# Start-up of the tensor engine: the spare matmuls ahead of the first projection and the handshake on the first weight slots

A Trainium2 kernel in raw Bass, reviewed for correctness before it was run.

## The reference

~~~python
import math
import jax, jax.numpy as jnp
from jax import lax
import numpy as np
D_MODEL = 2048
BATCH = 1
SEQ = 256
DEPTH = 1
MEM_LEN = 256
EPS = 1e-6
NSA_HEADS = 8
NSA_KV_GROUPS = 2
NSA_HPG = NSA_HEADS // NSA_KV_GROUPS
HEAD_DIM = 128
CMP_BLOCK = 32
CMP_STRIDE = 16
CMP_HIDDEN = 256
SEL_BLOCK = 64
SEL_TOPK = 16
SEL_LOCAL = 2
FORCE_SCORE = 1e4
WINDOW = 512
WIN_QBLOCK = 128
SEL_QCHUNK = 32
RET_HEADS = 4
RET_QK_DIM = 128
RET_V_DIM = 256
RET_CHUNK = 128
MEM_HEADS = 4
MEM_HEAD_DIM = 256
REL_BUCKETS = 32
REL_MAX_DIST = 128
D_FF = 5632
CONV_WIDTH = 3
NSA_Q = NSA_HEADS * HEAD_DIM
NSA_KV = 3 * 2 * NSA_KV_GROUPS * HEAD_DIM
NSA_GATES = 3 * NSA_HEADS
RET_QK = RET_HEADS * RET_QK_DIM
RET_V = RET_HEADS * RET_V_DIM
MEM_Q = MEM_HEADS * MEM_HEAD_DIM
N_BRANCH = 3
BRANCH_GATES = N_BRANCH * D_MODEL
SPLITS = (NSA_Q, NSA_KV, NSA_GATES, RET_QK, RET_QK, RET_V, RET_V, MEM_Q, BRANCH_GATES)
IN_COLS = NSA_Q + NSA_KV + NSA_GATES + 2 * RET_QK + 2 * RET_V + MEM_Q + BRANCH_GATES
kernel_name = 'hybrid_nsa_retention_memory_block'
def rmsnorm(x, g):
    xf = x.astype(jnp.float32)
    y = xf * lax.rsqrt(jnp.mean(xf * xf, axis=-1, keepdims=True) + EPS)
    return (y * g.astype(jnp.float32)).astype(x.dtype)
def t5_bucket(rel):
    n = jnp.maximum(rel, 0)
    max_exact = REL_BUCKETS // 2
    nf = jnp.maximum(n, 1).astype(jnp.float32)
    large = max_exact + (jnp.log(nf / max_exact) / math.log(REL_MAX_DIST / max_exact)
                         * (REL_BUCKETS - max_exact)).astype(jnp.int32)
    large = jnp.minimum(large, REL_BUCKETS - 1)
    return jnp.where(n < max_exact, n, large)
def masked_softmax(s, mask):
    s = jnp.where(mask, s.astype(jnp.float32), -1e30)
    m = jnp.max(s, axis=-1, keepdims=True)
    p = jnp.where(mask, jnp.exp(s - m), 0.0)
    return p / jnp.maximum(jnp.sum(p, axis=-1, keepdims=True), 1e-30)
def nsa_attention(q, kv, gates, tbl, pe_k, w1_k, w2_k, pe_v, w1_v, w2_v):
    B, G, Hg, S, dh = q.shape
    scale = dh ** -0.5
    t_pos = jnp.arange(S)
    k_c, v_c = kv[0, 0], kv[0, 1]
    k_s, v_s = kv[1, 0], kv[1, 1]
    k_w, v_w = kv[2, 0], kv[2, 1]
    n_cmp = (S - CMP_BLOCK) // CMP_STRIDE + 1
    starts = jnp.arange(n_cmp) * CMP_STRIDE
    tok = starts[:, None] + jnp.arange(CMP_BLOCK)[None, :]
    def compress(t, pe, w1, w2):
        blocks = t[:, :, tok] + pe
        flat = blocks.reshape(B, G, n_cmp, CMP_BLOCK * dh)
        return jax.nn.silu(flat @ w1) @ w2
    kc = compress(k_c, pe_k, w1_k, w2_k)
    vc = compress(v_c, pe_v, w1_v, w2_v)
    rel_c = t_pos[:, None] - (starts + CMP_BLOCK - 1)[None, :]
    s_cmp = jnp.einsum('bghsd,bgnd->bghsn', q, kc) * scale + tbl[:, :, t5_bucket(rel_c)]
    p_cmp = masked_softmax(s_cmp, rel_c >= 0)
    o_cmp = jnp.einsum('bghsn,bgnd->bghsd', p_cmp.astype(vc.dtype), vc)
    n_sel = S // SEL_BLOCK
    top_k = min(SEL_TOPK, n_sel)
    blk_start = jnp.arange(n_sel) * SEL_BLOCK
    overlap = ((starts[:, None] < blk_start[None, :] + SEL_BLOCK)
               & (starts[:, None] + CMP_BLOCK > blk_start[None, :])).astype(jnp.float32)
    imp = jnp.einsum('bghsn,nj->bgsj', p_cmp, overlap)
    cur = (t_pos // SEL_BLOCK)[:, None]
    jb = jnp.arange(n_sel)[None, :]
    forced = (jb == 0) | ((cur - jb >= 0) & (cur - jb < SEL_LOCAL))
    imp = jnp.where(forced, FORCE_SCORE, imp)
    imp = jnp.where(jb <= cur, imp, -1.0)
    _, sel_idx = lax.top_k(imp, top_k)
    n_ch = S // SEL_QCHUNK
    L = top_k * SEL_BLOCK
    q_ch = jnp.moveaxis(q.reshape(B, G, Hg, n_ch, SEL_QCHUNK, dh), 3, 0)
    idx_ch = jnp.moveaxis(sel_idx.reshape(B, G, n_ch, SEL_QCHUNK, top_k), 2, 0)
    offs = jnp.arange(SEL_BLOCK)
    g_i = jnp.arange(G)[None, :, None, None, None]
    h_i = jnp.arange(Hg)[None, None, :, None, None]
    gather = jax.vmap(jax.vmap(lambda src, ix: src[ix]))
    def sel_chunk(args):
        qc, ic, c0 = args
        t = c0 * SEL_QCHUNK + jnp.arange(SEL_QCHUNK)
        pos = (ic[..., None] * SEL_BLOCK + offs).reshape(B, G, SEL_QCHUNK, L)
        ks = gather(k_s, pos)
        vs = gather(v_s, pos)
        rel = t[None, None, :, None] - pos
        bias = tbl[g_i, h_i, t5_bucket(rel)[:, :, None]]
        s = jnp.einsum('bghcd,bgcld->bghcl', qc, ks) * scale + bias
        p = masked_softmax(s, (rel >= 0)[:, :, None])
        return jnp.einsum('bghcl,bgcld->bghcd', p.astype(vs.dtype), vs)
    o_sel = lax.map(sel_chunk, (q_ch, idx_ch, jnp.arange(n_ch)))
    o_sel = jnp.moveaxis(o_sel, 0, 3).reshape(B, G, Hg, S, dh)
    nqb = S // WIN_QBLOCK
    span = WINDOW + WIN_QBLOCK
    kpad = jnp.pad(k_w, ((0, 0), (0, 0), (WINDOW, 0), (0, 0)))
    vpad = jnp.pad(v_w, ((0, 0), (0, 0), (WINDOW, 0), (0, 0)))
    q_wb = jnp.moveaxis(q.reshape(B, G, Hg, nqb, WIN_QBLOCK, dh), 3, 0)
    a = jnp.arange(WIN_QBLOCK)[:, None]
    c = jnp.arange(span)[None, :]
    rel_w = WINDOW + a - c
    bias_w = tbl[:, :, t5_bucket(rel_w)]
    band = (rel_w >= 0) & (rel_w < WINDOW)
    def win_block(args):
        qb, i = args
        kb = lax.dynamic_slice_in_dim(kpad, i * WIN_QBLOCK, span, axis=2)
        vb = lax.dynamic_slice_in_dim(vpad, i * WIN_QBLOCK, span, axis=2)
        valid = band & (i * WIN_QBLOCK - WINDOW + c >= 0)
        s = jnp.einsum('bghqd,bgkd->bghqk', qb, kb) * scale + bias_w
        p = masked_softmax(s, valid)
        return jnp.einsum('bghqk,bgkd->bghqd', p.astype(vb.dtype), vb)
    o_win = lax.map(win_block, (q_wb, jnp.arange(nqb)))
    o_win = jnp.moveaxis(o_win, 0, 3).reshape(B, G, Hg, S, dh)
    o = gates[0] * o_cmp + gates[1] * o_sel + gates[2] * o_win
    return o.transpose(0, 3, 1, 2, 4).reshape(B, S, G * Hg * dh)
def rotate_half(x, cos, sin):
    x1, x2 = jnp.split(x, 2, axis=-1)
    return jnp.concatenate([x1 * cos - x2 * sin, x2 * cos + x1 * sin], axis=-1)
def retention(q, k, v):
    B, H, S, dk = q.shape
    dv = v.shape[-1]
    q = q.astype(jnp.float32)
    k = k.astype(jnp.float32)
    v = v.astype(jnp.float32)
    theta = 1.0 / (10000.0 ** jnp.linspace(0.0, 1.0, dk // 2, dtype=jnp.float32))
    ang = jnp.arange(S, dtype=jnp.float32)[:, None] * theta[None, :]
    cos, sin = jnp.cos(ang), jnp.sin(ang)
    q = rotate_half(q, cos, sin)
    k = rotate_half(k, cos, sin) * (dk ** -0.5)
    gamma = 1.0 - jnp.exp2(-5.0 - jnp.arange(H, dtype=jnp.float32))
    log_g = jnp.log(gamma)
    C = RET_CHUNK
    n = S // C
    j = jnp.arange(C, dtype=jnp.float32)
    diff = j[:, None] - j[None, :]
    dmat = jnp.where(diff >= 0, jnp.exp(jnp.maximum(diff, 0.0)[None] * log_g[:, None, None]), 0.0)
    xi = jnp.exp((j + 1.0)[None, :] * log_g[:, None])
    zeta = jnp.exp((C - 1.0 - j)[None, :] * log_g[:, None])
    g_chunk = jnp.exp(C * log_g)
    def to_chunks(t):
        return jnp.moveaxis(t.reshape(B, H, n, C, t.shape[-1]), 2, 0)
    def step(R, inp):
        qi, ki, vi = inp
        inner = jnp.einsum('bhid,bhmd->bhim', qi, ki) * dmat
        o = (jnp.einsum('bhim,bhme->bhie', inner, vi)
             + jnp.einsum('bhid,bhde->bhie', qi, R) * xi[:, :, None])
        R = R * g_chunk[:, None, None] + jnp.einsum('bhmd,bhme->bhde', ki * zeta[:, :, None], vi)
        return R, o
    R0 = jnp.zeros((B, H, dk, dv), jnp.float32)
    _, o = lax.scan(step, R0, (to_chunks(q), to_chunks(k), to_chunks(v)))
    o = jnp.moveaxis(o, 0, 2).reshape(B, H, S, dv)
    mu = jnp.mean(o, axis=-1, keepdims=True)
    var = jnp.mean(jnp.square(o - mu), axis=-1, keepdims=True)
    o = (o - mu) * lax.rsqrt(var + EPS)
    return o.transpose(0, 2, 1, 3).reshape(B, S, H * dv)
def memory_attention(mq, mk, mv):
    scale = mq.shape[-1] ** -0.5
    s = jnp.einsum('bshd,bmhd->bhsm', mq, mk).astype(jnp.float32) * scale
    p = jax.nn.softmax(s, axis=-1)
    o = jnp.einsum('bhsm,bmhd->bshd', p.astype(mv.dtype), mv)
    return o.reshape(mq.shape[0], mq.shape[1], -1)
def causal_dwconv(u, w, b):
    S = u.shape[1]
    up = jnp.pad(u, ((0, 0), (CONV_WIDTH - 1, 0), (0, 0)))
    y = b
    for kk in range(CONV_WIDTH):
        y = y + w[kk] * up[:, kk:kk + S]
    return y
def setup_inputs(seed: int = 0) -> dict:
    key = jax.random.key(seed)
    ks = jax.random.split(key, 26)
    f32 = jnp.float32
    def nrm(k, shape, scale):
        return jax.random.normal(k, shape, f32) * scale
    def gain(k):
        return 1.0 + 0.05 * jax.random.normal(k, (DEPTH, D_MODEL), f32)
    flat_cmp = CMP_BLOCK * HEAD_DIM
    return {
        'x': nrm(ks[0], (BATCH, SEQ, D_MODEL), 1.0),
        'mem': nrm(ks[1], (BATCH, MEM_LEN, D_MODEL), 1.0),
        'w_in': nrm(ks[2], (DEPTH, D_MODEL, IN_COLS), D_MODEL ** -0.5),
        'cmp_pe_k': nrm(ks[3], (DEPTH, CMP_BLOCK, HEAD_DIM), 0.5),
        'cmp_w1_k': nrm(ks[4], (DEPTH, flat_cmp, CMP_HIDDEN), flat_cmp ** -0.5),
        'cmp_w2_k': nrm(ks[5], (DEPTH, CMP_HIDDEN, HEAD_DIM), CMP_HIDDEN ** -0.5),
        'cmp_pe_v': nrm(ks[6], (DEPTH, CMP_BLOCK, HEAD_DIM), 0.5),
        'cmp_w1_v': nrm(ks[7], (DEPTH, flat_cmp, CMP_HIDDEN), flat_cmp ** -0.5),
        'cmp_w2_v': nrm(ks[8], (DEPTH, CMP_HIDDEN, HEAD_DIM), CMP_HIDDEN ** -0.5),
        'rel_bias': nrm(ks[9], (REL_BUCKETS, NSA_HEADS), 0.5),
        'w_mem_kv': nrm(ks[10], (DEPTH, D_MODEL, 2 * MEM_Q), D_MODEL ** -0.5),
        'w_br_nsa': nrm(ks[11], (DEPTH, NSA_Q, D_MODEL), NSA_Q ** -0.5),
        'w_br_ret': nrm(ks[12], (DEPTH, RET_V, D_MODEL), RET_V ** -0.5),
        'w_br_mem': nrm(ks[13], (DEPTH, MEM_Q, D_MODEL), MEM_Q ** -0.5),
        'w_o': nrm(ks[14], (DEPTH, D_MODEL, D_MODEL), D_MODEL ** -0.5),
        'w_up': nrm(ks[15], (DEPTH, D_MODEL, 2 * D_FF), D_MODEL ** -0.5),
        'conv_w': nrm(ks[16], (DEPTH, CONV_WIDTH, 2 * D_FF), CONV_WIDTH ** -0.5),
        'conv_b': nrm(ks[17], (DEPTH, 2 * D_FF), 0.01),
        'w_down': nrm(ks[18], (DEPTH, D_FF, D_MODEL), D_FF ** -0.5),
        'g_pre_mix': gain(ks[19]),
        'g_post_mix': gain(ks[20]),
        'g_mem': gain(ks[21]),
        'g_pre_ffn': gain(ks[22]),
        'g_post_ffn': gain(ks[23]),
    }
def reference(x, mem, w_in, cmp_pe_k, cmp_w1_k, cmp_w2_k, cmp_pe_v, cmp_w1_v, cmp_w2_v,
              rel_bias, w_mem_kv, w_br_nsa, w_br_ret, w_br_mem, w_o, w_up, conv_w, conv_b,
              w_down, g_pre_mix, g_post_mix, g_mem, g_pre_ffn, g_post_ffn):
    B, S, D = x.shape
    M = mem.shape[1]
    G, Hg, dh = NSA_KV_GROUPS, NSA_HPG, HEAD_DIM
    pts = np.cumsum(np.array(SPLITS))[:-1].tolist()
    tbl = rel_bias.T.reshape(G, Hg, REL_BUCKETS)
    for l in range(DEPTH):
        h = rmsnorm(x, g_pre_mix[l])
        proj = h @ w_in[l]
        nq, nkv, ngate, rq, rk, rv, rg, mq, bg = jnp.split(proj, pts, axis=-1)
        q_a = nq.reshape(B, S, G, Hg, dh).transpose(0, 2, 3, 1, 4)
        kv_a = nkv.reshape(B, S, 3, 2, G, dh).transpose(2, 3, 0, 4, 1, 5)
        gate_a = jax.nn.sigmoid(ngate.reshape(B, S, 3, G, Hg)).transpose(2, 0, 3, 4, 1)[..., None]
        y_a = nsa_attention(q_a, kv_a, gate_a.astype(x.dtype), tbl,
                            cmp_pe_k[l], cmp_w1_k[l], cmp_w2_k[l],
                            cmp_pe_v[l], cmp_w1_v[l], cmp_w2_v[l])
        q_r = rq.reshape(B, S, RET_HEADS, RET_QK_DIM).transpose(0, 2, 1, 3)
        k_r = rk.reshape(B, S, RET_HEADS, RET_QK_DIM).transpose(0, 2, 1, 3)
        v_r = rv.reshape(B, S, RET_HEADS, RET_V_DIM).transpose(0, 2, 1, 3)
        y_b = (retention(q_r, k_r, v_r).astype(x.dtype) * jax.nn.silu(rg))
        mem_n = rmsnorm(mem, g_mem[l])
        mkv = (mem_n @ w_mem_kv[l]).reshape(B, M, 2, MEM_HEADS, MEM_HEAD_DIM)
        y_c = memory_attention(mq.reshape(B, S, MEM_HEADS, MEM_HEAD_DIM),
                               mkv[:, :, 0], mkv[:, :, 1])
        bgate = jax.nn.sigmoid(bg.reshape(B, S, N_BRANCH, D))
        merged = (bgate[:, :, 0] * (y_a @ w_br_nsa[l])
                  + bgate[:, :, 1] * (y_b @ w_br_ret[l])
                  + bgate[:, :, 2] * (y_c @ w_br_mem[l]))
        x = x + rmsnorm(merged @ w_o[l], g_post_mix[l])
        h2 = rmsnorm(x, g_pre_ffn[l])
        u = causal_dwconv(h2 @ w_up[l], conv_w[l], conv_b[l])
        u_gate, u_val = jnp.split(u, 2, axis=-1)
        f = (jax.nn.gelu(u_gate, approximate=True) * u_val) @ w_down[l]
        x = x + rmsnorm(f, g_post_ffn[l])
    return x
_drawn_inputs = setup_inputs
def setup_inputs(seed=0):
    import zlib
    import numpy as np
    out = dict(_drawn_inputs(seed))
    spreads = {}
    factors = {'conv_b': 7.031,
     'g_mem': 5.878,
     'cmp_pe_k': 8.0,
     'cmp_w1_k': 5.173,
     'cmp_w2_k': 5.051,
     'rel_bias': 3.609}
    for name, (base, spread) in spreads.items():
        noise = np.random.default_rng([zlib.crc32(name.encode()), seed]).standard_normal(out[name].shape)
        drawn = base * np.exp(spread * noise) if base else spread * noise
        out[name] = __import__('jax').numpy.asarray(drawn.astype(out[name].dtype))
    for name, factor in factors.items():
        out[name] = (out[name] * factor).astype(out[name].dtype)
    return out
~~~

## The kernel before

This version passed the check below.

Parts that the change does not touch are left out, as marked.

~~~python
import math
from contextlib import ExitStack
import numpy as np
import concourse.bass as bass
from concourse import mybir
F32 = mybir.dt.float32
F32R = mybir.dt.float32r
ACT = mybir.ActivationFunctionType
ALU = mybir.AluOpType
AX = mybir.AxisListType
P = 128
S = 256
D = 2048
KT = D // P
TT = S // P
GW = 256
CK = 4
EPS = 1e-6
HEADS, GROUPS, DH = 8, 2, 128
HPG = HEADS // GROUPS
COPIES = 128 // HEADS
CB, CS = 32, 16
NC = (S - CB) // CS + 1
NC0 = (P - CB) // CS + 1
RH, RDK = 4, 128
MH, MD = 4, 256
FF = 5632
BUCKETS, MAXD = 32, 128
MASKED = -1e30
REL = 384
STEPS = FF // 512
SPARE = 20
C_NQ = 0
C_KV = 1024
C_NG = C_KV + 1536
C_RQ = C_NG + 24
C_RK = C_RQ + 512
C_RV = C_RK + 512
C_RG = C_RV + 1024
C_MQ = C_RG + 1024
C_BG = C_MQ + 1024
PHASES = [("mq", 4, 4), ("mk", 4, 4), ("mv", 4, 2), ("ma", 4, 4), ("mix", 10, 6),
# ... lines 43 to 50 left out
MIXED = [("nq", 1), ("kv", 2), ("kv", 3), ("kv", 4)]
A_X, A_M = 0, 4096
A_MQ, A_MK, A_MV = 0, 2048, 4096
A_NQ = 6144
A_KC, A_VC, A_KS, A_VS, A_KW, A_VW = (8192 + 512 * n for n in range(6))
A_RQ, A_RK, A_RSW, A_RV, A_RG = 0, 1024, 2048, 4096, 6144
A_MERGED, A_GATE, A_SQ = 0, 8192, 8192
A_SMALL = 11264
NSA_P = [(768, NC0), (0, P), (P, P), (768 + NC0, NC), (2 * P, S), (2 * P + S, S)]
W_P, W_PT, W_CT, W_QS = 0, 792, 1560, 1816
W_MP, W_MPT, W_MS, W_MVS = 0, 512, 1024, 1536
W_QR, W_RT, W_IN, W_YB = 0, 512, 1024, 1408
W_RGT = 2048
W_RB, W_ROW = 1408, 1536
W_RD, W_ONE, W_RX, W_RM = 512, 896, 2304, 2048
W_SIG, W_HID, W_HT = 0, 0, 1024
W_Y, W_PROD, W_TMP = 0, 1024, 0
# ... lines 68 to 70 left out
A_U, A_UB = 8192, 9216
UP_PAIRS = ((0, 1), (6, 7))
OUT_PARTS = [(0, 0, 1024), (0, 1024, 1024), (1, 0, 512), (1, 512, 512), (1, 1024, 512), (1, 1536, 512)]
NSA_LINKS = 11
PAIRS = ((0, 1), (2, 7))
DOWN_PAIRS = ((2, 3), (4, 5))
MEM_PAIRS = ((0, 5), (1, 6), (4, 7))
KEY_PAIRS = ((0, 5), (1, 7))
LAST_BANKS = ((0, 1, 6, 7), (2, 3, 4, 5))
NSA_BEFORE, NSA_AFTER = (0, 1, 2), (3,)
# ... lines 81 to 97 left out
def build(nc, x, w_in, cmp_w1_k, cmp_w2_k, cmp_w1_v, cmp_w2_v, rel_bias,
# ... lines 99 to 101 left out
    with ctx:
        def sb(name, shape, dt=F32):
            return ctx.enter_context(nc.sbuf_tensor(name, shape, dt))
        def sem(name):
            return ctx.enter_context(nc.semaphore(name))
# ... lines 107 to 111 left out
        wraw = sb("wraw", [P, 4, CK, GW])
        whi, wlo = (sb(n, [P, 4, CK, GW], F32R) for n in ("whi", "wlo"))
        arena = sb("arena", [P, 12288])
        tables = sb("tables", [P, 2048])
# ... lines 116 to 130 left out
        ps = [ctx.enter_context(nc.psum_tensor(f"bank{i}", [P, 512], F32)) for i in range(8)]
# ... lines 132 to 141 left out
        s_gpost = sem("post_gain_in")
        s_half, s_neg, s_pad, s_one, s_spare = sem("half_const"), sem("masked_row"), sem("pads_zero"), sem("ones"), sem("spare_done")
        s_ssq, s_sq, s_var, s_rstd = sem("squares"), sem("group_squares"), sem("mean_square"), sem("rstd")
        s_fs, s_fold, s_col = sem("feature_squares"), sem("squares_folded"), sem("token_sums")
# ... lines 146 to 170 left out
        X = arena[:, A_X:A_X + 4096].rearrange("p (t n) -> p t n", t=TT)
        M = arena[:, A_M:A_M + 4096].rearrange("p (t n) -> p t n", t=TT)
        GP = tables[:, :]
# ... lines 174 to 193 left out
        WO_LAST, UP_FIRST, DN_LAST = Q0["wo"] + 7, Q0["up0"], Q0["dn"] + 1
# ... lines 195 to 338 left out
        def _(pool):
            nc.gpsimd.memset(half, -0.5).then_inc(s_half, 1)
            pool.wait_ge(s_half, 1)
            nc.gpsimd.memset(whi[:, 3].rearrange("p k n -> p (k n)")[:, 0:640].bitcast(F32), 1.0).then_inc(s_one, 1)
            pool.wait_ge(s_one, 1)
            nc.gpsimd.memset(ones, 1.0).then_inc(s_one, 1)
# ... lines 345 to 353 left out
            rstd(0)
            rstd(1)
            pool.wait_ge(s_scr, 16)
            for b in range(2):
                pool.wait_ge(evac[b], G0["mk"] // 2)
            nc.gpsimd.tensor_copy(work[:, W_MS:W_MS + 512], arena[:, A_MQ:A_MQ + 512]).then_inc(m_qst, 1)
            for b in range(2):
                pool.wait_ge(evac[b], G0["ma"] // 2)
            def values(m):
                pool.wait_ge(m_qst, m + 1)
                pool.wait_ge(m_o, m + 1)
                nc.gpsimd.tensor_copy(work[:, W_MVS:W_MVS + 512], arena[:, bass.ds(512 * m + A_MV, 512)]).then_inc(m_vst, 1)
            with pool.Fori(0, MH - 1) as m:
                values(m)
                pool.wait_ge(m_s, m + 1)
                pool.wait_ge(m_vst, m + 1)
                nc.gpsimd.tensor_copy(work[:, W_MS:W_MS + 512], arena[:, bass.ds(512 * m + (A_MQ + 512), 512)]).then_inc(m_qst, 1)
            values(MH - 1)
            pool.wait_ge(s_bkl, 2)
            for b in range(2):
                pool.wait_ge(evac[b], G0["mix"] // 2 + 1)
            with pool.Fori(0, HEADS) as h:
                pool.wait_ge(a_s, h + 1)
                nc.gpsimd.tensor_copy(work[:, W_QS:W_QS + S], arena[:, bass.ds(S * h + A_NQ, S)]).then_inc(a_st, 1)
            pool.wait_ge(s_tab2, 16)
            pool.wait_ge(a_o, HEADS)
            pool.wait_ge(s_swap, 32)
            def qk(src):
                return src.rearrange("p (a n) -> p a n", a=2)
            def rotate(r):
                qr, turned = work[:, W_QR:W_QR + 512], work[:, W_RT:W_RT + 512]
                nc.gpsimd.tensor_tensor(qk(qr), qk(arena[:, A_RQ:A_RQ + 2048])[:, :, bass.ds(S * r, S)], qk(tables[:, 0:512]),
                                        ALU.mult).then_inc(r_c, 1)
                nc.gpsimd.tensor_tensor(qk(turned), qk(arena[:, A_RSW:A_RSW + 2048])[:, :, bass.ds(S * r, S)], qk(tables[:, 512:1024]),
                                        ALU.mult).then_inc(r_c, 1)
                pool.wait_ge(r_c, 2 * r + 2)
                nc.gpsimd.tensor_tensor(qr, qr, turned, ALU.add).then_inc(r_q, 1)
            def head_rstd(r):
                pool.wait_ge(r_v, r + 1)
                nc.gpsimd.tensor_tensor(st[:, 44:46], st[:, 42:44], half.to_broadcast([P, 2]), ALU.pow).then_inc(r_rs, 1)
            rotate(0)
            with pool.Fori(0, RH - 1) as r:
                pool.wait_ge(r_q, r + 1)
                pool.wait_ge(r_i, r + 1)
                rotate(r + 1)
                head_rstd(r)
            head_rstd(RH - 1)
            def half_rstd(n, at):
                pool.wait_ge(s_var, n + 1)
                nc.gpsimd.tensor_tensor(st[:, at + 4:at + 5], st[:, at + 2:at + 3], half, ALU.pow).then_inc(s_rstd, 1)
            nc.gpsimd.memset(work[:, W_ONE2:W_ONE2 + P], 1.0).then_inc(s_one2, 1)
            half_rstd(2, 0)
            half_rstd(3, 1)
            half_rstd(4, 6)
            half_rstd(5, 7)
            pool.wait_ge(pe_done, 4 * Q0["ffn"] + 4)
            nc.gpsimd.memset(arena[:, A_M:A_M + 4096], 0.0).then_inc(s_f0, 1)
            half_rstd(6, 0)
            half_rstd(7, 1)
        @block.scalar
        def _(act):
            def hi(q, c):
                act.wait_ge(loaded[c], 16 * q + 16)
                if isinstance(q, int) and q == WO_LAST:
                    act.wait_ge(pe_done, 4 * Q0["wo"])
                    nc.scalar.activation(held(0, c), wraw[:, c].rearrange("p k n -> p (k n)"), ACT.Copy).then_inc(hi_done, 1)
                    return
                if isinstance(q, int) and q == DN_LAST:
                    nc.scalar.activation(kept(0, c), wraw[:, c].rearrange("p k n -> p (k n)"), ACT.Copy).then_inc(hi_done, 1)
                    return
                if isinstance(q, int) and q == UP_FIRST:
                    act.wait_ge(pe_done, 4 * (q - 1) + (c - 3))
                elif not (isinstance(q, int) and q == 0):
                    act.wait_ge(pe_done, 4 * q + (c - 3))
                nc.scalar.activation(whi[:, c], wraw[:, c], ACT.Copy).then_inc(hi_done, 1)
            def ahead(q, chunks=range(4)):
                for c in chunks:
                    hi(q + 1, c)
            def plain(q0, trips):
                with act.Fori(0, trips) as i:
                    for j in range(2):
                        ahead(2 * i + (q0 + j))
            def square(n, c):
                if n:
                    act.wait_ge(s_col, n)
                nc.scalar.activation(squared(c), by_feature(n)[:, 4 * c:4 * c + 4, :].rearrange("p k s -> p (k s)"), ACT.Square).then_inc(s_fs, 1)
            def tiles_hi(dst, n, c):
                act.wait_ge((s_xt, s_mt_in)[n][c], 16)
                for p in range(2):
                    for k in (4 * c + 2 * p, 4 * c + 2 * p + 1):
                        e = nc.scalar.activation(dst[:, k, :], by_feature(n)[:, k, :], ACT.Copy,
                                                 scale=gain[:, n * KT + k:n * KT + k + 1])
                    e.then_inc(s_trh, 1)
            def small(q, n, pair, chunks=4):
                act.wait_ge(pe_done, 4 * q + chunks)
                if not (isinstance(n, int) and n == 0):
                    act.wait_ge(s_big, n)
                for u in range(2):
                    e = nc.scalar.activation(small_part(n)[:, S * u:S * (u + 1)], bank(pair[u], 1), ACT.Copy)
                e.then_inc(s_small, 1)
            act.wait_ge(s_half, 1)
            nc.scalar.activation(st[:, 61:62], half, ACT.Copy)
            act.wait_ge(s_gain, 16)
            for c in range(4):
                tiles_hi(h_hi, 0, c)
                if c == 3:
                    act.wait_ge(s_spare, 1)
                hi(0, c)
            for c in range(4):
                square(0, c)
                hi(1, c)
            act.wait_ge(s_pad, 3)
            small(0, 0, MEM_PAIRS[0])
            act.wait_ge(s_wg, 16)
            nc.scalar.activation(gates(0), wgr[:, :, :], ACT.Copy).then_inc(s_wgh, 1)
            ahead(1)
            small(1, 1, MEM_PAIRS[1])
            for c in range(4):
                tiles_hi(m_hi, 1, c)
                square(1, c)
                if c >= 2:
                    ahead(2, (2 * (c - 2), 2 * (c - 2) + 1))
            small(2, 2, MEM_PAIRS[2])
            for n in range(3, 8):
                ahead(n, (0, 1, 2))
                small(n, n, MEM_PAIRS[n % 2])
                ahead(n, (3,))
                if n == 3:
                    act.wait_ge(s_gtt, 1)
                    nc.scalar.activation(sig[:, :, :], ps[2][:, 256:304].rearrange("p (t n) -> p t n", t=TT), ACT.Tanh,
                                         scale=0.5).then_inc(s_gt, 1)
            plain(Q0["mv"], 2)
            for i in range(2):
                for j in range(2):
                    m, q = 2 * i + j, 2 * i + (Q0["ma"] + j)
                    act.wait_ge(m_nm, m + 1)
                    for t in range(TT):
                        e = nc.scalar.activation(work[:, W_MP + S * t:W_MP + S * (t + 1)], bank(2, t), ACT.Exp,
                                                 bias=st[:, 32 + t:33 + t], accum_out=st[:, 34 + t:35 + t])
                    e.then_inc(m_ex, 1)
                    ahead(q, (0, 1, 2))
                    small(q, 2 * i + (j + 8), KEY_PAIRS[j])
                    ahead(q, (3,))
                    act.wait_ge(m_o, m + 2)
                    nc.scalar.activation(m_hi[:, bass.ds(2 * m, 2), :], bank(6), ACT.Copy).then_inc(m_h, 1)
            def blocks_hi(n):
                act.wait_ge(s_bk, n + 1)
                nc.scalar.activation(blocks(n, 0), wblocks(n), ACT.Copy).then_inc(s_bkh, 1)
            q = Q0["mix"]
            ahead(q, (0, 1))
            blocks_hi(0)
            ahead(q, (2, 3))
            small(q, 12, KEY_PAIRS[0])
            for m, (kind, n) in enumerate(MIXED):
                q = Q0["mix"] + 1 + 2 * m
                ahead(q, (0, 1))
                if m == 0:
                    blocks_hi(1)
                ahead(q, (2, 3))
                ahead(q + 1, (0, 1))
                if n != 3:
                    small(q + 1, (13, 14, None, 15)[m], KEY_PAIRS[(m + 1) % 2], 3)
                ahead(q + 1, (2, 3))
            q = Q0["mix"] + 9
            ahead(q, (0,))
            act.wait_ge(s_htt, 1)
            nc.scalar.activation(work[:, W_HT:W_HT + 8 * CS], ps[7][:, 0:8 * CS], ACT.Tanh, scale=0.5).then_inc(s_ht, 1)
            ahead(q, (1, 2, 3))
            for g, ph in enumerate(("rqk", "rv")):
                with act.Fori(0, 2) as i:
                    for j in range(2):
                        h, q = 2 * i + (HPG * g + j), 2 * i + (Q0[ph] + j)
                        act.wait_ge(a_nm, h + 1)
                        for n, (o, w) in enumerate(NSA_P):
                            e = nc.scalar.activation(work[:, W_P + o:W_P + o + w], work[:, W_P + o:W_P + o + w], ACT.Exp,
                                                     bias=st[:, n:n + 1], accum_out=st[:, 12 + n:13 + n])
                        e.then_inc(a_ex, 1)
                        ahead(q, NSA_BEFORE)
                        act.wait_ge(a_t, h + 1)
                        nc.scalar.activation(work[:, W_PT + 384:W_PT + 768], ps[5][:, 0:384], ACT.Copy)
                        nc.scalar.activation(work[0:NC, W_CT + P:W_CT + 2 * P], ps[5][0:NC, 384:512], ACT.Copy).then_inc(a_ta, 1)
                        ahead(q, NSA_AFTER)
                        act.wait_ge(a_o, h + 1)
                        nc.scalar.activation(m_hi[:, bass.ds(h + 8, 1), :], ps[6][:, 0:S].unsqueeze(1), ACT.Copy).then_inc(a_h, 1)
            for i in range(2):
                q = Q0["rg"] + 2 * i
                ahead(q)
                ahead(q + 1, (0, 1, 2))
                act.wait_ge(pe_done, 4 * (q + 1) + 4)
                for t in range(TT):
                    if 2 * i + t:
                        act.wait_ge(s_rgv, 2 * i + t)
                    nc.scalar.activation(work[:, W_RGT:W_RGT + 512], ps[PAIRS[i][t]][:, :], ACT.Tanh, scale=half_rstd_col(t)).then_inc(s_rgt, 1)
                ahead(q + 1, (3,))
            def gate_tanh(n, i):
                act.wait_ge(pe_done, 4 * (Q0[f"bg{n}"] + 2 * i + 1) + 4)
                for t in range(TT):
                    e = nc.scalar.activation(token_rows(A_GATE, t, i), ps[PAIRS[i % 2][t]][:, :], ACT.Tanh, scale=half_rstd_col(t))
                e.then_inc(evac[i % 2], 1)
            def merged_hi(g):
                for b in range(2):
                    act.wait_ge(s_mt, 2 * g + b + 1)
                    nc.scalar.activation(m_hi[:, 4 * g + 2 * b:4 * g + 2 * b + 2, :].rearrange("p k s -> p (k s)"), ps[4 + b][:, :],
                                         ACT.Copy, scale=0.5).then_inc(s_mgh, 1)
            for n in range(3):
                for b in range(2):
                    act.wait_ge(evac[b], G0[f"bg{n}"] // 2)
                for i in range(4):
                    q = Q0[f"bg{n}"] + 2 * i
                    for j in range(2):
                        ahead(q + j, (0, 1, 2))
                        if j:
# ... lines 566 to 671 left out
        def _(dve):
            V = nc.vector
# ... lines 674 to 677 left out
            def lo(q, c):
# ... lines 679 to 685 left out
                else:
                    V.tensor_tensor(wlo[:, c], wraw[:, c], whi[:, c].bitcast(F32), ALU.subtract).then_inc(lo_done, 1)
            def ahead(q, chunks=range(4)):
                for c in chunks:
# ... lines 690 to 1141 left out
        def _(pe):
            T = nc.tensor
            def chunk_t(q, c, b, hi_, lo_, k0, first, last):
                pe.wait_ge(lo_done, 4 * q + (c + 1))
                for k in range(CK):
                    for t in range(2):
                        wh, wl = whi[:, c, k, t * P:(t + 1) * P], wlo[:, c, k, t * P:(t + 1) * P]
                        xh, xl = hi_(k0 + k), lo_(k0 + k)
                        o = bank(b, t)
# ... lines 1151 to 1154 left out
            def chunk_n(q, c, b, hi_, lo_, k0, first, last):
                pe.wait_ge(lo_done, 4 * q + (c + 1))
                for k in range(CK):
                    for t in range(TT):
                        xh, xl = hi_(k0 + k)[:, t * P:(t + 1) * P], lo_(k0 + k)[:, t * P:(t + 1) * P]
                        wh, wl = whi[:, c, k, :], wlo[:, c, k, :]
                        o = bank(b, t)
                        T.matmul(o, xh, wh, start=first and k == 0 and t == 0, stop=False, skip_group_check=True)
# ... lines 1163 to 1165 left out
            def chunk_w(q, c, pair, hi_, lo_, k0, first, last):
                pe.wait_ge(lo_done, 4 * q + (c + 1))
                vh, vl = wide(whi, c), wide(wlo, c)
                for t in range(TT):
                    o = ps[pair[t]][:, :]
# ... lines 1171 to 1176 left out
            def chunk_u(q, c, j, hi_, lo_, k0, first, last):
                pe.wait_ge(lo_done, 4 * q + (c + 1))
                for k in range(CK):
                    for t in range(2):
                        T.matmul(ps[UP_PAIRS[j][t]][:, :], whi[:, c, k, t * P:(t + 1) * P], hx[:, :, k0 + k, :], start=first and k == 0,
                                 stop=False, skip_group_check=True)
                for k in range(CK):
# ... lines 1184 to 1187 left out
            def chunk_d(q, c, pair, x2, k0, first, last):
                pe.wait_ge(hi_done, 4 * q + (c + 1))
                for k in range(CK):
                    for u in range(2):
                        T.matmul(ps[pair[u]][:, :], whi[:, c, k, u * P:(u + 1) * P], x2[:, :, k0 + k, :], start=first and k == 0,
                                 stop=False, skip_group_check=True)
                pe.wait_ge(lo_done, 4 * q + (c + 1))
# ... lines 1195 to 1199 left out
            def chunk_w_half(q, c, t, pair, hi_, lo_, k0, last):
# ... lines 1201 to 1203 left out
                for k in range(2):
# ... lines 1205 to 1207 left out
                    else:
                        vh, vl = wide(whi, c)[:, k, :], wide(wlo, c)[:, k, :]
                    T.matmul(o, xh, vh, start=False, stop=False)
                    T.matmul(o, xh, vl, start=False, stop=False)
# ... lines 1212 to 1215 left out
                    e.then_inc(s_woh, 1)
            def chunk_n_half(q, c, t):
                if t == 0:
                    pe.wait_ge(lo_done, 4 * q + (c + 1))
                pe.wait_ge(s_trl, KT + 8 * t + 2 * c + 2)
                o = ps[UP_PAIRS[0][0]][:, S * t:S * (t + 1)]
                for k in range(CK):
                    xh, xl = (v[:, 4 * c + k, t * P:(t + 1) * P] for v in (h_hi, h_lo))
                    T.matmul(o, xh, whi[:, c, k, :], start=t == 0 and c == 0 and k == 0, stop=False, skip_group_check=True)
                    T.matmul(o, xh, wlo[:, c, k, :], start=False, stop=False, skip_group_check=True)
                    e = T.matmul(o, xl, whi[:, c, k, :], start=False, stop=c == 3 and k == CK - 1, skip_group_check=True)
                if t:
                    e.then_inc(pe_done, 1)
            def normed_transposes(t, pairs):
                for p in pairs:
                    if p == 0:
                        pe.wait_ge(s_trl, KT + 8 * t)
                    if p in (0, 4, 6):
                        pe.wait_ge(s_x2, 3 * t + {0: 1, 4: 2, 6: 3}[p])
                    if p >= 4:
                        pe.wait_ge(s_trl, KT + 8 * t + p - 3)
                    for k in (2 * p, 2 * p + 1):
                        e = T.transpose(half_tile(t, k), X[:, t, k * P:(k + 1) * P], eye[:, :])
                    e.then_inc(s_tr, 1)
            def up_rows_transposes():
                pe.wait_ge(s_ub, 1)
                for f in range(2):
                    for t in range(TT):
                        e = T.transpose(ps[UP_PAIRS[0][1]][:, S * f + P * t:S * f + P * (t + 1)],
                                        arena[:, A_UB + S * t + P * f:A_UB + S * t + P * (f + 1)], eye[:, :])
                e.then_inc(s_ut, 1)
            def tiles(src, first=0):
                return lambda k: src[:, first + k, :]
            def flat(src):
                return lambda k: src[:, S * k:S * (k + 1)]
            def second_rstd_to_rows():
                pe.wait_ge(s_one2, 1)
                pe.wait_ge(s_dg, 2)
                for t in range(TT):
                    e = T.matmul(ps[2][:, P * t:P * (t + 1)], work[:, W_ONE2:W_ONE2 + P], work[:, W_DIAG + P * t:W_DIAG + P * (t + 1)],
                                 start=True, stop=True)
                e.then_inc(s_r2, 1)
            H, MM = (tiles(h_hi), tiles(h_lo)), (tiles(m_hi), tiles(m_lo))
            YM = MM
            YA = (tiles(m_hi, 8), tiles(m_lo, 8))
            YR = (flat(r_hi), flat(r_lo))
            def bank_free(b, before):
                if not (isinstance(before, int) and before == 0):
                    pe.wait_ge(evac[b], before)
            def quad(chunk, q, b, before, x_, between={}, tiles_ready=None):
                if -1 in between:
                    between[-1]()
                bank_free(b, before)
                for c in range(4):
                    if tiles_ready is not None:
                        pe.wait_ge(tiles_ready[0], tiles_ready[1] + 2 * c + 2)
                    chunk(q, c, b, *x_, 4 * c, c == 0, c == 3)
                    if c in between:
                        between[c]()
            def quad_d(q, b, pair, before, x2, between={}, tiles_ready=None):
                if -1 in between:
                    between[-1]()
                bank_free(b, before)
                for c in range(4):
                    if tiles_ready is not None:
                        pe.wait_ge(tiles_ready[0], tiles_ready[1] + 2 * c + 2)
                    chunk_d(q, c, pair, x2, 4 * c, c == 0, c == 3)
                    if c in between:
                        between[c]()
            def group(q, chunks, i, phase, x_, between={}, tiles_ready=None):
                if phase == "mv":
                    for b in range(2 * i):
                        pe.wait_ge(evac[b], G0[phase] // 2)
                else:
                    for b in range(2):
                        if b == i % 2 or (i == 0 and phase == "rg"):
                            pe.wait_ge(evac[b], G0[phase] // 2 + i // 2)
                pair = PAIRS[(i + (phase == "mv")) % 2]
                for c in range(chunks):
                    if tiles_ready is not None:
                        pe.wait_ge(tiles_ready[0], tiles_ready[1] + c + 1)
                    chunk_w(q + c // 4, c % 4, pair, *x_, 2 * c, c == 0, c == chunks - 1)
                    if c in between:
                        between[c]()
            def octets(ph, x_):
                for i in range(G0_COUNT[ph]):
                    group(Q0[ph] + 2 * i, 8, i, ph, x_)
            def quads(chunk, ph, trips, x_, k=0):
                with pe.Fori(0, trips) as i:
                    for j in range(2):
                        quad(chunk, 2 * i + (Q0[ph] + k + j), j, i + (G0[ph] + k) // 2, x_)
            def token_sums(n):
                pe.wait_ge(s_one, 2)
                pe.wait_ge(s_fold, n + 1)
                for t in range(TT):
                    e = T.matmul(ps[2 + n][:, t:t + 1], squared(0)[:, P * t:P * (t + 1)], ones[:, 0:1], start=True, stop=True)
                e.then_inc(s_col, 1)
            def rstd_to_rows(n):
                pe.wait_ge(s_rd, n + 1)
                for t in range(TT):
                    e = T.matmul(ps[2 + n][:, P * t:P * (t + 1)], ones, diag_x(t), start=True, stop=True)
                e.then_inc(s_rt, 1)
            for free in (m_o, a_s):
                pe.sem_inc(free, 1)
            pe.wait_ge(s_one, 1)
            for n in range(SPARE):
                flat_ones = whi[:, 3].rearrange("p k n -> p (k n)")
                e = T.matmul(ps[3][:, :], flat_ones[:, 512:640], flat_ones[:, 0:512], start=True, stop=True)
            e.then_inc(s_spare, 1)
            quad_d(0, 0, MEM_PAIRS[0], 0, hx, tiles_ready=(s_trl, 0))
            quad_d(1, 1, MEM_PAIRS[1], 0, hx, {2: lambda: token_sums(0)})
            quad_d(2, 0, MEM_PAIRS[2], 0, hx, {0: lambda: rstd_to_rows(0)})
            pe.wait_ge(evac[0], 1)
            pe.wait_ge(s_oh, 48)
            pe.wait_ge(s_neg, 1)
            T.matmul(ps[3][:, 0:REL], work[0:BUCKETS + 1, W_RB:W_RB + P],
                     work[0:BUCKETS + 1, 1024:1024 + REL], start=True, stop=True).then_inc(s_br, 1)
            pe.wait_ge(s_wgl, 1)
            for k in range(KT):
                w = wg[:, 48 * k:48 * k + P]
                T.matmul(ps[2][:, 0:S], w, h_hi[:, k, :], start=k == 0, stop=False)
                e = T.matmul(ps[2][:, 0:S], w, h_lo[:, k, :], start=False, stop=k == KT - 1)
            e.then_inc(s_gp, 1)
            def gates_to_tokens():
                pe.wait_ge(s_gc, 1)
                for t in range(TT):
                    e = T.matmul(ps[2][:, 256 + 24 * t:256 + 24 * (t + 1)], work[0:48, W_SIG + P * t:W_SIG + P * (t + 1)],
                                 stack[0:48, 32:56], start=True, stop=True)
                e.then_inc(s_gtt, 1)
            def memory_sums():
                pe.wait_ge(s_rbc, 1)
                token_sums(1)
            quad_d(3, 1, MEM_PAIRS[1], 1, hx, {2: memory_sums, 3: gates_to_tokens})
            pe.wait_ge(s_trl, KT)
            for n in range(4):
                quad_d(Q0["mk"] + n, n % 2, MEM_PAIRS[n % 2], (G0["mk"] + n) // 2, mx, {0: lambda: rstd_to_rows(1)} if n == 0 else {})
            pe.wait_ge(s_gt, 1)
            octets("mv", MM)
            for i in range(2):
                for j in range(2):
                    m, q = 2 * i + j, 2 * i + (Q0["ma"] + j)
                    def scores():
                        pe.wait_ge(m_qst, m + 1)
                        if m == 0:
                            pe.wait_ge(evac[1], G0["ma"] // 2)
                        for t in range(TT):
                            for d in range(2):
                                e = T.matmul(bank(2, t), work[:, W_MS + S * d + P * t:W_MS + S * d + P * (t + 1)],
                                             arena[:, bass.ds(512 * m + (A_MK + S * d), S)], start=d == 0, stop=d == 1)
                        e.then_inc(m_s, 1)
                    def transposes():
                        pe.wait_ge(m_p, m + 1)
                        for u in range(TT):
                            for t in range(TT):
                                e = T.transpose(bank(4, u)[:, t * P:(t + 1) * P], work[:, W_MP + S * t + P * u:W_MP + S * t + P * (u + 1)], eye[:, :])
                        e.then_inc(m_t, 1)
                    def output():
                        pe.wait_ge(m_te, m + 1)
                        pe.wait_ge(m_vst, m + 1)
                        pe.wait_ge(m_l, m + 1)
                        for d in range(2):
                            for u in range(TT):
                                e = T.matmul(bank(6, d), work[:, W_MVS + S * u + P * d:W_MVS + S * u + P * (d + 1)],
                                             work[:, W_MPT + S * u:W_MPT + S * (u + 1)], start=u == 0, stop=u == 1)
                        e.then_inc(m_o, 1)
                    quad_d(q, j, KEY_PAIRS[j], i + G0["ma"] // 2, hx, {-1: scores, 2: transposes, 3: output})
            def hidden():
                pe.wait_ge(s_cpo, 2)
                for a in range(2):
                    for t in range(2):
                        e = T.matmul(ps[7][:, 32 * (2 * a + t):32 * (2 * a + t + 1)],
                                     work[0:4 * CS, W_HID + S * a + P * t:W_HID + S * a + P * (t + 1)], stack[0:4 * CS, 0:32],
                                     start=True, stop=True)
                e.then_inc(s_htt, 1)
            def compressed():
                pe.wait_ge(s_hcp, 1)
                pe.wait_ge(s_pe2, 32)
                for t in range(2):
                    T.matmul(ps[7][:, 8 * CS:10 * CS], w2[:, 0, t, :], hid[:, 0, t, :], start=t == 0, stop=t == 1)
                for g2 in range(GROUPS):
                    for t in range(2):
                        e = T.matmul(ps[7][0:NC, 256 + DH * g2:256 + DH * (g2 + 1)], hid[:, 1, t, CS * g2:CS * g2 + NC],
                                     w2[:, 1, t, :], start=t == 0, stop=t == 1)
                e.then_inc(s_kc, 1)
            def compress_chunk(q, c, m, n):
                pe.wait_ge(s_bkl, m // 2 + 1)
                o = ps[2 + m // 2][:, 0:S]
                pe.wait_ge(lo_done, 4 * q + c + 1)
                for k in range(CK):
                    at = 4 * CS * (16 * (m % 2) + 4 * n + k)
                    x_ = (r_hi, r_lo)[m // 2][:, at:at + P]
                    T.matmul(o, x_, whi[:, c, k, :], start=m % 2 == 0 and n == 0 and k == 0, stop=False)
                    e = T.matmul(o, x_, wlo[:, c, k, :], start=False, stop=m % 2 == 1 and n == 3 and k == CK - 1)
                e.then_inc(pe_done, 1)
            g = G0["mix"]
            quad_d(Q0["mix"], 0, KEY_PAIRS[0], g // 2, hx)
            for m, (kind, n) in enumerate(MIXED):
                q, b = Q0["mix"] + 1 + 2 * m, (m + 1) % 2
                bank_free(b, (g + m + 1) // 2)
                for i in range(4):
                    at = (q + i // 2, 2 * (i % 2))
                    if n == 3:
                        chunk_n(*at, b, *H, 4 * i, i == 0, i == 3)
                    else:
                        chunk_d(*at, KEY_PAIRS[b], hx, 4 * i, i == 0, i == 3)
                    compress_chunk(at[0], at[1] + 1, m, i)
            quad(chunk_n, Q0["mix"] + 9, 1, (g + 5) // 2, H, {0: hidden, 2: compressed})
            for g, ph in enumerate(("rqk", "rv")):
                with pe.Fori(0, 2) as i:
                    for j in range(2):
                        h, q = 2 * i + (HPG * g + j), 2 * i + (Q0[ph] + j)
                        def scores():
                            pe.wait_ge(a_st, h + 1)
                            if g == 0 and j == 0:
# ... lines 1430 to 1541 left out
            def last_down(q, s, u):
# ... lines 1543 to 1545 left out
                for t in range(TT):
                    if t:
                        pe.wait_ge(s_dn, 8 * s + 4)
                    for g in range(4):
                        o = ps[LAST_BANKS[t][g]][:, :]
                        for c in range(2):
# ... lines 1552 to 1554 left out
                            if g < 2:
                                vh, vl = wide(whi, n), wide(wlo, n)
                            else:
                                vh, vl = (kept(b, n - 4).rearrange("p (k n) -> p k n", k=2) for b in range(2))
# ... lines 1559 to 1572 left out
def constants():
# ... lines 1574 to 1586 left out
    cos = np.tile(np.cos(ang), (2, 1))
# ... lines 1588 to 1599 left out
_INS = ["x", "w_in", "cmp_w1_k", "cmp_w2_k", "cmp_w1_v", "cmp_w2_v", "rel_bias",
# ... lines 1601 to 1615 left out
def kernel(**inputs):
# ... lines 1617 to 1622 left out
    args = [nc.dram_tensor(n, a.shape, mybir.dt.from_np(a.dtype), kind="ExternalInput").ap() for n, a in arrays.items()]
    scratch = nc.dram_tensor("bias_rows", (P, HEADS, REL), F32).ap()
    out = nc.dram_tensor("out_y", (1, S, D), F32, kind="ExternalOutput").ap()
# ... lines 1626 to 1629 left out
~~~

## The change

The change drops the 20 spare matmuls that the tensor engine ran on a block of ones before its first real quad. The scalar engine no longer waits for them before it writes the first high part of weight slot 3. The tensor engine goes straight from its start-up semaphore work to `quad_d(0, ...)`, and the results are meant to be unchanged because nothing reads the spare product.

~~~diff
--- before.py
+++ after.py
@@ -455,10 +455,8 @@
             nc.scalar.activation(st[:, 61:62], half, ACT.Copy)
             act.wait_ge(s_gain, 16)
             for c in range(4):
                 tiles_hi(h_hi, 0, c)
-                if c == 3:
-                    act.wait_ge(s_spare, 1)
                 hi(0, c)
             for c in range(4):
                 square(0, c)
                 hi(1, c)
@@ -1317,12 +1315,8 @@
                 e.then_inc(s_rt, 1)
             for free in (m_o, a_s):
                 pe.sem_inc(free, 1)
             pe.wait_ge(s_one, 1)
-            for n in range(SPARE):
-                flat_ones = whi[:, 3].rearrange("p k n -> p (k n)")
-                e = T.matmul(ps[3][:, :], flat_ones[:, 512:640], flat_ones[:, 0:512], start=True, stop=True)
-            e.then_inc(s_spare, 1)
             quad_d(0, 0, MEM_PAIRS[0], 0, hx, tiles_ready=(s_trl, 0))
             quad_d(1, 1, MEM_PAIRS[1], 0, hx, {2: lambda: token_sums(0)})
             quad_d(2, 0, MEM_PAIRS[2], 0, hx, {0: lambda: rstd_to_rows(0)})
             pe.wait_ge(evac[0], 1)
~~~

## The check

The check is the build for the chip, then a run in the instruction-level simulator with its race detector on. The run must end, and the outputs must be finite and agree with the reference within bounds. The ways it can end:

A. it passes
B. a data race: two accesses to the same memory (SBUF, PSUM or DRAM) that nothing orders, a PSUM bank conflict among them
C. a semaphore race: a wait that different increments can meet, or an increment or clear that is not ordered with a wait and can change what the wait sees
D. deadlock or hang: instructions wait on each other for ever, whether the build finds the cycle, the simulator stops, or the run times out
E. NaN or inf turns up in an output or on the way
F. wrong values: finite, but they differ from the reference by more than the check allows
G. a read of memory that was never written or still holds another tile's data, or an access out of bounds
H. the build refuses the kernel: no space, an operand or instruction that the hardware rules do not allow, or a check of the builder such as low-precision accumulation
I. the chip stops the program with an error

## The review, before the run

The edit removes a producer of `s_spare`, its only visible consumer, and a block of matmuls. The question is what else that handshake was ordering.

**Slot 3 of `whi` (least trusted).** GpSimd still runs `nc.gpsimd.memset(whi[:, 3].rearrange("p k n -> p (k n)")[:, 0:640].bitcast(F32), 1.0).then_inc(s_one, 1)`. A slot holds CK*GW = 4*256 = 1024 fp32 per partition, so the memset covers its first 640 elements. ScalarE writes all 1024 in `hi(0, 3)`: `nc.scalar.activation(whi[:, c], wraw[:, c], ACT.Copy)`. The two writes overlap on 640 elements of every partition.

Before the change the order was a chain:
- the memset incremented `s_one`;
- PE passed `pe.wait_ge(s_one, 1)`, ran the 20 matmuls and incremented `s_spare`;
- ScalarE passed `act.wait_ge(s_spare, 1)` at c == 3.

After the change, ScalarE's waits up to `hi(0, 3)` are these:
- `s_half` >= 1. This is incremented by the memset of `half`, which precedes the `whi` memset, so it says nothing about the latter.
- `s_gain` >= 16, which by its count is a DMA completion.
- `s_xt[c]` >= 16 inside `tiles_hi`, also a DMA count.
- `loaded[c]` >= 16 inside `hi`, the load of `wraw`.

For q = 0 the `pe_done` wait is skipped by `elif not (isinstance(q, int) and q == 0)`. None of these follows from `s_one` unless a left-out line issues one of those loads after the memset. The visible GpSimd code issues no DMA, and the first loads have no reason to wait for the ones.

PE keeps `pe.wait_ge(s_one, 1)`, but ScalarE waits on nothing PE does before `hi(0, 3)`. So the memset and the activation are two unordered writes to the same SBUF bytes. DVE's read of `whi[:, 3]` for `lo(0, 3)` follows the ScalarE write and is likewise unordered with the memset.

**Would values go wrong?** Probably not in time. The memset is about 640 elements near the start, while `hi(0, 3)` comes after DMA loads and four rounds of `tiles_hi`. The Trainium skill's architecture overview says engines run independently and synchronise only through semaphores, so elapsed time is not an order. A detector that follows semaphore edges reports this pair. One that looks only at accesses overlapping in time could let it through.

**`ones` and `s_one`.** The second memset still brings `s_one` to 2. `token_sums` waits for 2, and GpSimd waits for 1 between the two increments, so each value has one meaning. Safe.

**`s_spare`.** The wait and the increment go together, so no wait is left without a producer. An unused semaphore does no harm. No deadlock.

**`ps[3]`.** The spare product was never read. The visible early writers, the `s_br` matmul, `token_sums(1)` and `rstd_to_rows(1)`, all use `start=True`, so they do not depend on earlier contents or written-bits. Safe.

**`pe_done`, `hi_done`, `lo_done`.** The spare matmuls incremented none of them, so every later threshold such as `4 * q + (c - 3)` is unchanged. Safe.

**First PE reads.** `quad_d(0, ...)` waits on `s_trl`, then on `hi_done` and `lo_done` per chunk, so it reads `whi[:, 3]` after ScalarE's write. PE also holds `s_one` >= 1, so its own read is ordered with the memset. Safe.

**Shapes, dtypes, numerics.** No operand or layout changes. The arithmetic of the output is the same.

The missing companion edit is the memset itself. Either it should go with the matmuls that used it, or ScalarE should wait for `s_one` before `hi(0, 3)`.

Chances: A 10%, B 84%, C 1%, D 1%, E 1%, F 1%, G 1%, H 0.5%, I 0.5%.

Forecast: B.

## The result

The version failed with a data race.

~~~text
RaceCondition: Single-core race (core 0)
WRITE(whi) without proper synchronization with prior op WRITE(whi) which is Pool instruction #6, but this WRITE is only synchronized with Pool instructions through #5.
Prior Instruction I-1347 :  PL Memset wait:S[half_const]>=1 out=[dt.float32@whi_set+3072:[[4096, 128], [1, 640]]] mode=Const constant=1065353216  update:S[ones]++1
Current Instruction I-1512 : ACT Activation wait:S[loaded3]>=16 out=[dt.float32r@whi_set+3072:[[4096, 128], [1, 1024]]] in=[dt.float32@wraw_set+3072:[[4096, 128], [1, 1024]], 0, 1, 0] func=ActivationFunctionType.Copy  update:S[hi_done]++1
~~~

## The repair

A later version passed the same check. Against the failing version:

~~~diff
--- before.py
+++ after.py
@@ -450,18 +450,20 @@
                     act.wait_ge(s_big, n)
                 for u in range(2):
                     e = nc.scalar.activation(small_part(n)[:, S * u:S * (u + 1)], bank(pair[u], 1), ACT.Copy)
                 e.then_inc(s_small, 1)
             act.wait_ge(s_half, 1)
             nc.scalar.activation(st[:, 61:62], half, ACT.Copy)
             act.wait_ge(s_gain, 16)
             for c in range(4):
                 tiles_hi(h_hi, 0, c)
+                if c == 3:
+                    act.wait_ge(s_one, 1)
                 hi(0, c)
             for c in range(4):
                 square(0, c)
                 hi(1, c)
             act.wait_ge(s_pad, 3)
             small(0, 0, MEM_PAIRS[0])
             act.wait_ge(s_wg, 16)
             nc.scalar.activation(gates(0), wgr[:, :, :], ACT.Copy).then_inc(s_wgh, 1)
             ahead(1)
~~~

## Why

The change deleted the 20 spare matmuls on PE and the handshake that followed them. It left in place the Pool memset that had filled their operand.

That memset is `nc.gpsimd.memset(whi[:, 3].rearrange("p k n -> p (k n)")[:, 0:640].bitcast(F32), 1.0).then_inc(s_one, 1)`. The same bytes are then written by ScalarE in `hi(0, 3)`, through `nc.scalar.activation(whi[:, c], wraw[:, c], ACT.Copy)`.

The tool's message fits this pair exactly. A slot of `whi` is 4 * 256 = 1024 elements, and a partition row is 4 * 1024 = 4096. Both writes start at offset 3072 = 3 * 1024, which is slot 3. The memset covers 640 elements with the constant 1065353216, the bit pattern of 1.0 in fp32. The activation covers all 1024. Its wait, `S[loaded3]>=16`, is `16 * q + 16` with q = 0 and c = 3.

Before the change a chain ran between the two writes:

- The memset raised `s_one`.
- PE passed `pe.wait_ge(s_one, 1)`, ran the spare matmuls and raised `s_spare`.
- ScalarE passed `act.wait_ge(s_spare, 1)` at c == 3 and then wrote slot 3.

The wait on `s_spare` looked as if it protected PE's read of the ones from being overwritten. It also carried, through PE, the only order between the Pool write and the ScalarE write.

After the change ScalarE still waits for `s_half`, which the memset of `half` raises one Pool instruction earlier. It then waits for the DMA counts `s_gain`, `s_xt` and `loaded`. For q = 0 the branch `elif not (isinstance(q, int) and q == 0):` skips the wait on `pe_done`.

So ScalarE knows of Pool's work up to the memset of `half` and no further. This agrees with "only synchronized with Pool instructions through #5", the slot memset being #6. That #5 is the memset of `half` is read from the code order; the message does not name it.

The repair puts `if c == 3:` and `act.wait_ge(s_one, 1)` before `hi(0, c)`. The slot memset is the first to raise `s_one`. The second raise comes from the memset of `ones`, which stands behind `pool.wait_ge(s_one, 1)`. A value of 1 therefore proves that the slot memset has completed.

This cures the race. It orders the two writes directly, without PE in between. DVE's later read of the slot, which comes after the ScalarE write, is ordered with it. Both lines of the repair serve this purpose and nothing else was changed.

The memset stays in the program. In the code shown its ones have no reader left, since ScalarE overwrites the whole slot. Removing it as well would need the counts of `s_one` adjusted, because Pool and PE wait for 1 and `token_sums` waits for 2; no run of that variant is shown.

The evidence does not settle whether the failing version's output values would have been right. The report names one pair of accesses and shows no comparison.

## On a chip

The race is real on a chip: the Trainium architecture overview says that the engines run independently and synchronise only through semaphores. If the memset landed after both the ScalarE write and DVE's read of the slot, 640 of the 1024 high weight parts in slot 3 would be 1.0 on every partition while the low parts still belonged to the true high parts, and the first quad would compute wrong values. If it landed between the two, DVE would take the low parts from the ones, since it subtracts `whi` from `wraw`, and they would make up for at least part of the error. By the code the memset comes early and the activation comes after DMA loads, so the bad order looks unlikely; no chip run is shown.

## The review in hindsight

The review forecast B and named the pair that the tool reported. The deciding step was to list every wait that ScalarE passes before `hi(0, 3)` and to ask of each whether it implies the slot memset. The closest one, `s_half`, was rejected because its increment precedes that memset, and this matches the tool's "through #5".

It also noticed that `pe.wait_ge(s_one, 1)` survived on PE without giving ScalarE any order, and it proposed the wait that the repair adds. Its 10% for a pass seems to have rested on a detector that might look only at overlap in time. The message speaks of missing synchronisation, so that reserve was not needed. One small gap remains: it offered removal of the memset as the other remedy without saying that the waits on `s_one` would have to change with it.

## What to carry to other kernels

When work is removed together with its semaphore, list every pair of accesses that the removed wait ordered, including pairs ordered only through a third engine. Here a wait that seemed to guard a read also ordered two writes on engines with no direct wait between those writes. If the removed work had an operand prepared elsewhere, such as a memset, check that preparation too: if it stays, check that each later access to the same bytes is still ordered with it, and if it goes, recheck every wait on the semaphore it raised. An early write does not count as ordered merely because the later one stands behind long DMA loads.
